# A change to a kernel

A Trainium2 kernel in raw Bass. Each change is traced through the code before it is run; then its result is given, and at the end why.

## The inputs

From the reference program:

~~~python
D_MODEL = 1024
BATCH = 1
SEQ = 128
DEPTH = 1
DEC_BATCH = 1
DEC_SEQ = 1024
PAST_LEN = 128
GRID_W = 64
GLA_HEADS = 4
GLA_KEY = D_MODEL // 2
GLA_VAL = D_MODEL
GLA_DK = GLA_KEY // GLA_HEADS
GLA_DV = GLA_VAL // GLA_HEADS
GATE_RANK = 16
GLA_TAU = 16.0
GLA_CHUNK = 64
S5_WIDTH = D_MODEL
S5_GROUP = 16
S5_GROUPS = S5_WIDTH // S5_GROUP
S5_STATE = 64
S5_CHUNK = 128
LRU_WIDTH = 3 * D_MODEL // 2
LRU_BLOCK = 128
LRU_BLOCKS = LRU_WIDTH // LRU_BLOCK
LRU_CONV = 4
LRU_C = 8.0
MLP_HIDDEN = 4 * D_MODEL
ALPHA = (2.0 * DEPTH) ** 0.25
BETA = (8.0 * DEPTH) ** -0.25
IN_WIDTHS = (GLA_KEY, GLA_KEY, GLA_VAL, GLA_VAL, 2 * GATE_RANK, S5_WIDTH, LRU_WIDTH, LRU_WIDTH, 3 * D_MODEL)
IN_COLS = sum(IN_WIDTHS)
kernel_name = "hybrid_gla_s5_rglru_flow_step"
F32 = jnp.float32
~~~

The reference program's inputs, by name, type and shape:

~~~text
x_prompt: float32 [1, 128, 1024]
x_sample: float32 [1, 1024, 1024]
state_gla: float32 [1, 1, 2, 4, 128, 256]
state_s5_re: float32 [1, 1, 2, 64, 64]
state_s5_im: float32 [1, 1, 2, 64, 64]
state_lru: float32 [1, 1, 2, 1536]
c: float32 [1, 1024]
c_ctx: float32 [1024]
w_ada: float32 [1, 1024, 6144]
b_ada: float32 [1, 6144]
w_in: float32 [1, 1024, 10272]
gla_w_gate: float32 [1, 2, 16, 512]
gla_b_gate: float32 [1, 2, 512]
gla_norm_g: float32 [1, 1024]
s5_lam_re: float32 [1, 2, 64, 64]
s5_lam_im: float32 [1, 2, 64, 64]
s5_log_step: float32 [1, 2, 64]
s5_b_re: float32 [1, 64, 64, 16]
s5_b_im: float32 [1, 64, 64, 16]
s5_c_re: float32 [1, 64, 16, 64]
s5_c_im: float32 [1, 64, 16, 64]
s5_d: float32 [1, 1024]
s5_w_glu: float32 [1, 1024, 1024]
lru_conv_w: float32 [1, 4, 1536]
lru_conv_b: float32 [1, 1536]
lru_w_a: float32 [1, 2, 12, 128, 128]
lru_b_a: float32 [1, 2, 1536]
lru_w_i: float32 [1, 2, 12, 128, 128]
lru_b_i: float32 [1, 2, 1536]
lru_lam: float32 [1, 2, 1536]
w_br_gla: float32 [1, 1024, 1024]
w_br_s5: float32 [1, 1024, 1024]
w_br_lru: float32 [1, 1536, 1024]
w_out: float32 [1, 1024, 1024]
ln1_g: float32 [1, 1024]
ln1_b: float32 [1, 1024]
ln2_g: float32 [1, 1024]
ln2_b: float32 [1, 1024]
w_mlp_in: float32 [1, 1024, 4096]
w_mlp_out: float32 [1, 4096, 1024]
~~~

## The kernel

This version passes the check below. Parts that the changes do not touch are left out, as marked.

~~~python
from contextlib import ExitStack
import numpy as np
import concourse.bass as bass
from concourse import mybir
F32 = mybir.dt.float32
F32R = mybir.dt.float32r
I32 = mybir.dt.int32
ALU = mybir.AluOpType
ACT = mybir.ActivationFunctionType
P = 128
D = 1024
KD = D // P
# ... lines 13 to 38 left out
GROUPS = 64
S5P = 64
S5I = 16
SCH = 8
NCH = T // SCH
NCC = TC // SCH
NCS = TS // SCH
# ... lines 46 to 48 left out
UW = 1024
# ... lines 50 to 75 left out
        self.nc, self.ctx, self.dram = nc, ctx, dram
# ... lines 77 to 87 left out
class Stream:
    def __init__(self, core, ctx, name, raw_width=UW):
# ... lines 90 to 97 left out
        self.split_done = core.sem(f"{name}_split_done")
        self.proj_done = core.sem(f"{name}_proj_done")
        self.bank_free = [core.sem(f"{name}_bank_free{s}") for s in range(2)]
    def prime(self, sync):
        sync.sem_inc(self.split_done, 2)
# ... lines 103 to 105 left out
    def load(self, sync, u, par, src, width=UW):
        sync.wait_ge(self.split_done, u + 1)
        sync.dma_start(self.raw[par][:, 0:width], src).then_inc(self.raw_in[par], 16)
    def split(self, pool, u, par, q, groups_before, width=UW, used=None):
        pool.wait_ge(self.raw_in[par], 16 * q + 16)
        if used is None:
            pool.wait_ge(self.proj_done, groups_before + PROJ0)
        else:
            pool.wait_ge(used[0], used[1])
        w = slice(0, width)
        pool.tensor_tensor(self.hi[par][:, w], self.raw[par][:, w], self.core.zero.to_broadcast([P, width]),
                           ALU.add).then_inc(self.hi_done, 1)
        pool.wait_ge(self.hi_done, u + 1)
        pool.tensor_tensor(self.lo[par][:, w], self.raw[par][:, w], self.hi[par][:, w].bitcast(F32),
                           ALU.subtract).then_inc(self.split_done, 1)
    def split_hi(self, act, u, par, q, used):
        act.wait_ge(self.raw_in[par], 16 * q + 16)
        if used is not None:
            act.wait_ge(used[0], used[1])
        act.activation(self.hi[par][:], self.raw[par], ACT.Copy).then_inc(self.hi_done, 1)
    def split_lo(self, pool, u, par):
        pool.wait_ge(self.hi_done, u + 1)
        pool.tensor_tensor(self.lo[par][:], self.raw[par], self.hi[par][:].bitcast(F32),
                           ALU.subtract).then_inc(self.split_done, 1)
    def project(self, pe, u, par, q, rhi, rlo, set_=None, nk=KD, k0=0, wait_split=True, start=True, stop=True,
                free=None):
        set_ = par if set_ is None else set_
        if wait_split:
            pe.wait_ge(self.split_done, u + 3)
# ... lines 135 to 146 left out
def modulate_and_lru(core, hhi, hlo, mod):
    nc, dram = core.nc, core.dram
    with ExitStack() as ctx:
# ... lines 150 to 155 left out
        S = Stream(core, ctx, "lru")
# ... lines 157 to 186 left out
        it = [sb(f"it{d}", [P, T]) for d in range(2)]
# ... lines 188 to 191 left out
        (params_in, lw_in, lw_hi_done, lw_done, zero_done, z_done, c_done, dve_s, act_s, x_mm, x_free, y_mm,
         y_free, g_mm, g_free, conv_done, xh_done, xl_done, tanh_done, s_done, f_done, b_done, dir_done, y_done,
         y_out, fin_out) = (
            sem(n) for n in (
                "params_in", "lw_in", "lw_hi_done", "lw_done", "zero_done", "z_done", "c_done", "dve_s", "act_s",
                "x_mm", "x_free", "y_mm", "y_free", "g_mm", "g_free", "conv_done", "xh_done", "xl_done",
                "tanh_done", "s_done", "f_done", "b_done", "dir_done", "y_done", "y_out", "fin_out"))
# ... lines 199 to 206 left out
        with nc.Block() as block:
            @block.sync
            def _(sync):
                sync.sem_inc(S.split_done, 2)
# ... lines 211 to 231 left out
                def store_y(i):
                    sync.wait_ge(y_done, i + 1)
                    sync.dma_start(dram["y_lru"][i + 1], y[:]).then_inc(y_out, 16)
# ... lines 235 to 276 left out
                sync.wait_ge(y_out, 16 * LBLK)
            @block.gpsimd
            def _(pool):
# ... lines 280 to 284 left out
                S.split_lo(pool, 0, 0)
                S.split_lo(pool, 1, 1)
                gates_lo(0)
                S.split_lo(pool, 2, 0)
                for i in range(LBLK):
                    if i + 1 < LBLK:
                        S.split_lo(pool, 2 * i + 3, 1)
                    if i + 2 < LBLK:
                        S.split_lo(pool, 2 * i + 4, 0)
# ... lines 294 to 296 left out
            def _(pe):
                def band(u, b, out):
                    cols = slice(b * BW, (b + 1) * BW)
                    if b == 0:
                        pe.wait_ge(S.split_done, u + 3)
# ... lines 302 to 353 left out
            def _(act):
                def unit_hi(u):
                    if u < 2 * LBLK:
                        if u >= 2:
                            act.wait_ge(x_mm if u % 2 == 0 else y_mm, NB * (u // 2))
                        S.split_hi(act, u, u % 2, u // 2, None)
# ... lines 360 to 390 left out
                def sigmoids(i, first, count):
                    for g in range(first, first + count):
# ... lines 393 to 396 left out
                        dst = rt[d] if q % 2 == 0 else it[d]
                        col = (PC_BA if q % 2 == 0 else PC_BI) + d
                        act.wait_ge(g_mm, GN * i + g + 1)
                        act.activation(dst[:, b * BW:(b + 1) * BW], core.bank[5 + g % 3][:, 0:BW], ACT.Sigmoid,
# ... lines 401 to 461 left out
            def _(dve):
# ... lines 463 to 519 left out
                def combine(i):
                    for d, at_t in ((0, TC - 1), (1, 0)):
                        st.mark(dve.tensor_copy(fin[:, d, i:i + 1], ht[d][:, at_t:at_t + 1]))
                    if i:
                        dve.wait_ge(y_out, 16 * i)
# ... lines 525 to 583 left out
def gla(core, hhi, hlo):
    nc, dram = core.nc, core.dram
    with ExitStack() as ctx:
# ... lines 587 to 591 left out
        S = Stream(core, ctx, "gla")
# ... lines 593 to 624 left out
        y_out = [sem(f"y_out{b}") for b in range(NB)]
# ... lines 626 to 724 left out
        with nc.Block() as block:
            @block.sync
            def _(sync):
                sync.sem_inc(S.split_done, 2)
# ... lines 729 to 738 left out
                def store_y(h, j):
# ... lines 740 to 742 left out
                    sync.dma_start(dram["y_gla"][2 * h + 2 + w][:, cols], o[h % 2][:, w, cols]).then_inc(y_out[b], 16)
# ... lines 744 to 776 left out
                for b in range(NB):
                    sync.wait_ge(y_out[b], 32 * HEADS)
# ... lines 779 to 781 left out
            def _(pool):
# ... lines 783 to 787 left out
                for u in range(len(UNITS)):
                    S.split_lo(pool, u, u % 2)
            @block.tensor
            def _(pe):
                def band(n):
                    u, b = divmod(n, NB)
                    if b == 0:
                        pe.wait_ge(S.split_done, u + 3)
# ... lines 796 to 903 left out
            def _(act):
                st = Chain(act, act_s)
                def unit_hi(u):
                    if u < len(UNITS):
                        if u >= 2:
                            act.wait_ge(band_mm, NB * (u - 1))
                        S.split_hi(act, u, u % 2, u // 2, None)
# ... lines 911 to 1033 left out
            def _(dve):
# ... lines 1035 to 1063 left out
                def collect(h, s):
                    d, n = STEPS[s]
                    dve.wait_ge(o_mm, NSTEP * h + s + 1)
                    if d == 0 and n % NB == 0 and h >= 2:
                        dve.wait_ge(y_out[n // NB], 32 * (h - 1))
# ... lines 1069 to 1074 left out
                def advance(h, s):
# ... lines 1076 to 1083 left out
                    for c in range(2):
                        dst = end_state(s, c)
                        if dst is None:
# ... lines 1087 to 1091 left out
                        if src is None:
                            st(dve.tensor_copy(dst[:], update_psum(s, c)))
                        else:
                            st(dve.scalar_tensor_tensor(dst[:], src[:], dec[d][:, 2 * n + half:2 * n + half + 1],
# ... lines 1096 to 1219 left out
G4 = 4
NBT = GROUPS // G4
LAGS = SCH + 1
KW = SCH * S5I
def s5_and_gates(core, hhi, hlo):
    nc, dram = core.nc, core.dram
    with ExitStack() as ctx:
# ... lines 1227 to 1237 left out
        LAST = NBT
        RESET = (NCC, NCS)
        S = Stream(core, ctx, "s5")
        pww = [sb(f"pww{c}", [P, GROUPS, SCH]) for c in "ri"]
# ... lines 1242 to 1251 left out
        up = [g[:].rearrange("p (s c) -> p s c", s=SCH) for g in gate]
        with ExitStack() as early:
# ... lines 1254 to 1268 left out
            tabq = [tmp_sb(f"tabq{n}", [P, 2, 4 * G4, NCH]) for n in range(2)]
            tabt = tmp_sb("tabt", [P, 2, 4 * G4, NCC * 4])
        wt = [sb(f"wt{c}", [P, G4 * P]) for c in "ri"]
        wtmp = sb("wtmp", [P, G4 * P])
        win = sb("win", [P, 2 * G4, P])
        HN = NCH + 2
        def out_weights(s):
            return [sb(f"ca{s}{c}", [P, G4 * LAGS * S5I]) for c in "ri"]
        def input_buffer(s):
            return sb(f"ub{s}", [P, G4, NCH])
        def table_buffer(s):
            return sb(f"tab{s}", [P, 2, G4, NCH])
        ca = [out_weights(0)]
        bblk = [[sb(f"bblk{s}{c}", [P, G4, 2 * S5I]) for c in "ri"] for s in range(2)]
        catmp = sb("catmp", [P, G4 * LAGS * S5I])
        ca += [out_weights(1)]
        rt = [sb(f"rot{n}", [P, G4, NCH]) for n in range(2)]
        coef = sb("coef", [P, G4, NCH])
        sb("s5_pad", [P, 8])
        ub, tab = [input_buffer(0)], [table_buffer(0)]
        hn = [sb(f"hn{s}", [P, 2, G4, HN]) for s in range(2)]
        wias = [sb(f"wia{s}", [P, G4, P]) for s in range(2)]
        ub += [input_buffer(s) for s in (1, 2)]
        tab += [table_buffer(1)]
        yb = [sb(f"yb{s}", [P, G4, NCH]) for s in range(2)]
        kst = [sb(f"kst{s}", [32, G4, KW]) for s in range(2)]
        v = sb("s5v", [P, 2, G4, NCH])
        (lam_in, p_in, act_p, trig, dve_s, pw_done, pq_done, bb_done, lag_mm, lag_done, lag_out, tab_done, tab_in0, tab_in1,
         band_done, band_free, item_done, item_free, w_done, w_free, wt_done, ca_done, pool_s, coef_done, bblk_done,
         scan_done, rot_done, fin_s, hn_done, kd_out, y_out0, y_out1, fin_out, const_done) = (
            sem(n) for n in (
                "lam_in", "p_in", "act_p", "trig", "dve_s", "pw_done", "pq_done", "bb_done", "lag_mm", "lag_done", "lag_out",
                "tab_done", "tab_in0", "tab_in1", "band_done", "band_free", "item_done", "item_free", "w_done", "w_free",
# ... lines 1302 to 1309 left out
        tab_in, y_out = [tab_in0, tab_in1], [y_out0, y_out1]
# ... lines 1311 to 1316 left out
        def v3(ap, a):
            return ap.rearrange("p (g a i) -> p g a i", g=G4, a=a)
# ... lines 1319 to 1326 left out
        T_ITEM, K_ITEM, Y_ITEM = [0], [], []
        count = 2
        for n in range(LAST + 1):
            if n + 1 < NBT:
                T_ITEM.append(count)
                count += 2
            if n < NBT:
                K_ITEM.append(count)
                count += 1
            if n:
                Y_ITEM.append(count)
                count += 2
        with nc.Block() as block:
            @block.sync
            def _(sync):
# ... lines 1342 to 1358 left out
                def load_u(n):
                    sync.wait_ge(u_st[(n // 2) % 2], 16 * (n // 4 + 1))
                    for s in range(SCH):
                        src = dram["u_d"][n * G4 * S5I:(n + 1) * G4 * S5I].rearrange("(g j) s c -> j g s c", j=S5I)[:, :, s, :]
# ... lines 1363 to 1369 left out
                def store_tab(q):
                    sync.wait_ge(tab_done, q + 1)
                    dst = dram["s5_tab"][4 * q:4 * q + 4].rearrange("b p x g c -> p x b (g c)")
                    src = tabq[q % 2][:].rearrange("p x (b g) c -> p x b (g c)", b=4)
                    for x in range(2):
                        sync.dma_start(dst[:, x], src[:, x]).then_inc(tab_out[q % 2], 16)
# ... lines 1376 to 1378 left out
                    load_unit(m)
                    store_u(m - 2)
                load_unit(UNITS_U - 1)
                store_tab(0)
                sync.wait_ge(lag_done, 1)
                sync.dma_start(dram["kd"].rearrange("(b g) j d i -> (g j) b d i", g=P // S5I)[:, :, SCH - 1, :],
                               lag0[:]).then_inc(lag_out, 16)
                store_u(UNITS_U - 3)
                load_unit(UNITS_U)
                store_u(UNITS_U - 2)
                load_unit(UNITS_U + 1)
                store_tab(1)
                load_unit(UNITS_U + 2)
                store_u(UNITS_U - 1)
                load_unit(UNITS_U + 3)
                store_tab(2)
                sync.wait_ge(tab_out[0], 64)
                load_u(0)
                load_tab(0)
                load_unit(UNITS_U + 4)
                store_tab(3)
                sync.wait_ge(tab_out[1], 64)
                sync.wait_ge(lag_out, 16)
                sync.sem_inc(const_done, 1)
                def units_from(n):
                    first = [b for s in range(4) for b in bands(n, s)]
                    return [b // NB + 2 for b in first if b % NB == 0 and b // NB + 2 < UNITS]
                for n in range(LAST + 1):
                    for u in units_from(n):
                        load_unit(u)
                    if n + 1 < NBT:
                        if n >= 2:
                            sync.wait_ge(item_done, Y_ITEM[n - 2] + 1 + 1)
                        load_u(n + 1)
                        if n >= 1:
                            sync.wait_ge(rot_done, n)
                        load_tab(n + 1)
                    if n < NBT:
                        sync.wait_ge(item_free, K_ITEM[n] + 1)
                        kd = dram["kd"][n * G4:(n + 1) * G4].rearrange("g j d i -> j g (d i)")
                        ks = kst[n % 2]
                        sync.dma_start(kd[:, :, SCH * S5I:(2 * SCH - 1) * S5I],
                                       ks[0:S5I, :, 0:(SCH - 1) * S5I]).then_inc(kd_out, 16)
                        sync.dma_start(kd[:, :, 0:(SCH - 1) * S5I],
                                       ks[S5I:2 * S5I, :, S5I:SCH * S5I]).then_inc(kd_out, 16)
# ... lines 1424 to 1430 stand in the diff
                        sync.wait_ge(kd_out, 32 * n + 32)
                        if n >= 2:
                            sync.wait_ge(item_done, Y_ITEM[n - 2] + 1 + 1)
                        for s in range(SCH):
                            d0 = (SCH - 1 - s) * S5I
                            sync.dma_start(wias[n % 2][s * S5I:(s + 1) * S5I], kd[:, :, d0:d0 + P]).then_inc(wia_in[n % 2], 16)
                sync.wait_ge(fin_s, 2 * NBT)
                sync.dma_start(dram["new_s5"], fins[:]).then_inc(fin_out, 16)
                sync.wait_ge(fin_out, 16)
                for s in range(2):
                    sync.wait_ge(y_out[s], 128 * (NBT // 2))
                    sync.wait_ge(gate_out[s], 16 * (UNITS_G // 2))
            @block.gpsimd
            def _(pool):
                st = Chain(pool, pool_s)
                def input_weights(n):
                    gs = slice(n * G4, (n + 1) * G4)
                    if n == 0:
                        pool.wait_ge(tab_done, 1)
                        pool.wait_ge(pq_done, 4)
                    else:
                        pool.wait_ge(item_done, T_ITEM[n - 1] + 1 + 1)
                    w4 = [v3(wt[c][:], SCH) for c in range(2)]
                    x4 = v3(wtmp[:], SCH)
                    wsb = [pww[c][:, gs, :].unsqueeze(3).to_broadcast([P, G4, SCH, S5I]) for c in range(2)]
                    bbb = [bb[c][:, gs, :].unsqueeze(2).to_broadcast([P, G4, SCH, S5I]) for c in range(2)]
                    st.mark(pool.tensor_tensor(w4[0], wsb[0], bbb[0], ALU.mult))
                    st(pool.tensor_tensor(x4, wsb[1], bbb[1], ALU.mult))
                    st(pool.tensor_tensor(w4[0], w4[0], x4, ALU.subtract))
                    st.mark(pool.tensor_tensor(w4[1], wsb[0], bbb[1], ALU.mult))
                    st(pool.tensor_tensor(x4, wsb[1], bbb[0], ALU.mult))
                    st(pool.tensor_tensor(w4[1], w4[1], x4, ALU.add))
                    pool.sem_inc(wt_done, 1)
                def splits(bs):
                    for b in bs:
                        if b % NB == NB - 1 and b // NB + 2 < UNITS:
                            S.split_lo(pool, b // NB + 2, b // NB % 2)
                st(pool.memset(mask[:], 1.0))
                st(pool.memset(mask[:, 0:1], 0.0))
                st(pool.memset(mask[H1, RESET[0]:RESET[0] + 1], 0.0))
                st(pool.memset(mask[H2, RESET[1]:RESET[1] + 1], 0.0))
                for u in range(2):
                    S.split_lo(pool, u, u)
                splits(range(BANDS_U))
                input_weights(0)
                splits(range(BANDS_U, BANDS_U + LEAD))
                for n in range(LAST + 1):
# ... lines 1478 to 1481 left out
                    if n + 2 < NBT:
# ... lines 1483 to 1486 left out
            def _(pe):
                def band(n):
                    u, b = divmod(n, NB)
                    par = u % 2
                    if b == 0:
                        pe.wait_ge(S.split_done, u + 3)
# ... lines 1493 to 1502 left out
                def item(k):
                    if k >= 2:
                        pe.wait_ge(item_free, k - 1)
# ... lines 1506 to 1514 left out
                def inputs(n):
                    pe.wait_ge(item_free, T_ITEM[n] + 1 + 1)
# ... lines 1517 to 1519 left out
                    for g in range(G4):
# ... lines 1521 to 1527 left out
                def lag_blocks(n):
# ... lines 1529 to 1533 left out
                    for g in range(G4):
# ... lines 1535 to 1538 left out
                def outputs(n):
# ... lines 1540 to 1543 left out
                    for x in range(2):
                        bk = item(Y_ITEM[n] + x)
# ... lines 1546 to 1569 left out
                for n in range(LAST + 1):
                    if n < NBT:
# ... lines 1572 to 1574 left out
                    if n + 1 < NBT:
# ... lines 1576 to 1578 left out
                    if n < NBT:
# ... lines 1580 to 1587 left out
            def _(act):
# ... lines 1589 to 1593 left out
                for u in range(2):
                    S.split_hi(act, u, u, 0, (band_done, 3 * u))
# ... lines 1596 to 1598 left out
                def ahead(n):
                    u, b = divmod(n, NB)
                    if b == NB - 1 and u + 2 < UNITS:
                        S.split_hi(act, u + 2, u % 2, u // 2 + 1, (band_done, 3 * (u + 2)))
                def input_powers(c):
                    act.activation(pww[c][H1, :, ::-1], pw[c][H1, 0:SCH, :].rearrange("p l g -> p g l"), ACT.Copy)
                    act.activation(pww[c][H2], pw[c][H2, 0:SCH, :].rearrange("p l g -> p g l"), ACT.Copy).then_inc(pq_done, 1)
                def output_powers(c):
                    act.activation(pq[c][H1], pw[c][H1].rearrange("p l g -> p g l"), ACT.Copy)
                    act.activation(pq[c][H2, :, 0:1], pw[c][H2, 0:1, :].rearrange("p l g -> p g l"), ACT.Copy)
                    act.activation(pq[c][H2, :, SCH:0:-1], pw[c][H2, 1:LAGS, :].rearrange("p l g -> p g l"),
                                   ACT.Copy).then_inc(pq_done, 1)
                def evac_u(n):
# ... lines 1612 to 1615 left out
                    nb = BW // SCH
                    act.activation(up[u % 2][:, :, b * nb:(b + 1) * nb],
                                   core.bank[n % 2][:, 0:BW].rearrange("p (c s) -> p s c", s=SCH),
# ... lines 1619 to 1636 left out
                def evac_t(n):
                    for x in range(2):
                        k = T_ITEM[n] + x
                        act.wait_ge(item_done, k + 1)
                        act.activation(win[:, 4 * x:4 * x + 4, :], core.bank[2 + k % 2][:, :].rearrange("p (a m) -> p a m", a=4),
                                       ACT.Copy).then_inc(item_free, 1)
                def evac_k(n):
# ... lines 1644 to 1649 left out
                    act.activation(kst[n % 2][:], core.bank[2 + k % 2][0:2 * S5I, :].rearrange("p (g a) -> p g a", a=KW),
                                   ACT.Copy).then_inc(item_free, 1)
                def resets(n):
                    gs = slice(n * G4, (n + 1) * G4)
# ... lines 1654 to 1660 left out
                def evac_y(n):
                    if n >= 2:
                        act.wait_ge(y_out[n % 2], 128 * (n // 2))
                    for x in range(2):
                        k = Y_ITEM[n] + x
                        act.wait_ge(item_done, k + 1)
                        act.activation(yb[n % 2][:, 2 * x:2 * x + 2, :],
                                       core.bank[2 + k % 2][:, 0:2 * NCH].rearrange("p (g c) -> p g c", c=NCH),
                                       ACT.Gelu_apprx_tanh).then_inc(item_free, 1)
                def decay(n):
                    if n:
                        act.wait_ge(scan_done, n)
                    for g in range(G4):
                        ins = act.activation(coef[:, g, :], mask[:], ACT.Copy, scale=m8[:, n * G4 + g:n * G4 + g + 1])
                    ins.then_inc(coef_done, 1)
                def b_blocks(n):
                    gs = slice(n * G4, (n + 1) * G4)
                    for c in range(2):
                        act.activation(bblk[n % 2][c][H1, :, 0:S5I], bb[c][H1, gs, :], ACT.Copy)
                        ins = act.activation(bblk[n % 2][c][H2, :, S5I:2 * S5I], bb[c][H2, gs, :], ACT.Copy)
                    ins.then_inc(bblk_done, 1)
                for b in range(BANDS_U):
                    evac_u(b)
                    if b == 6:
                        act.wait_ge(pw_done, 1)
                        act.wait_ge(p_in, 16 * 11)
                    if b in (6, 7):
                        input_powers(b - 6)
                    if b in (9, 10):
                        output_powers(b - 9)
                for b in range(BANDS_U, BANDS_U + LEAD - HELD):
                    evac_gate(b)
                act.wait_ge(tab_done, 1)
                act.wait_ge(pool_s, 4)
                evac_t(0)
                act.wait_ge(blk_clear, 1)
                b_blocks(0)
                for b in range(BANDS_U + LEAD - HELD, BANDS_U + LEAD):
                    evac_gate(b)
                act.wait_ge(tab_done, 4)
                decay(0)
                for n in range(LAST + 1):
                    for b in bands(n, 0):
                        evac_gate(b)
                    if n + 1 < NBT:
                        evac_t(n + 1)
                    for b in bands(n, 1):
                        evac_gate(b)
                    if n:
                        resets(n - 1)
                    if n < NBT:
                        evac_k(n)
                        if n + 1 < NBT:
                            b_blocks(n + 1)
                    for b in bands(n, 2):
                        evac_gate(b)
                    if n + 1 < NBT:
                        decay(n + 1)
                    if n:
# ... lines 1720 to 1725 stand in the diff
                TT, TS_, STT = dve.tensor_tensor, dve.tensor_scalar, dve.scalar_tensor_tensor
                M, A_, SB = ALU.mult, ALU.add, ALU.subtract
                re, im = lam[:, 0, :], lam[:, 1, :]
                s_ = sm
                dve.wait_ge(lam_in, 16 * 6)
                dve.wait_ge(act_p, 1)
                st(TT(s_[1], re, s_[0], M))
                dve.sem_inc(trig, 1)
                ROUND = 1.5 * 2.0 ** 23
                C1, C2 = 6.28125, 0.0019350051879882812
                C3 = 2 * np.pi - C1 - C2
                st(TT(s_[2], im, s_[0], M))
                st(TS_(s_[5], s_[2], 1 / (2 * np.pi), ROUND, M, A_))
                st(TS_(s_[5], s_[5], ROUND, None, SB))
                for cst in (C1, C2, C3):
                    st(STT(s_[2], s_[5], -float(cst), s_[2], M, A_))
                st(TS_(s_[2], s_[2], 3.1415925, -3.1415925, ALU.min, ALU.max))
                dve.sem_inc(trig, 1)
                dve.wait_ge(act_p, 4)
                st(TT(s_[4], s_[4], s_[4], M))
                st(TS_(s_[4], s_[4], -2.0, 1.0, M, A_))
                st.mark(dve.memset(pw[0][:, 0, :], 1.0))
                st.mark(dve.memset(pw[1][:, 0, :], 0.0))
                st.mark(TT(pw[0][:, 1, :], s_[1], s_[4], M))
                st(TT(pw[1][:, 1, :], s_[1], s_[3], M))
                ar, ai = pw[0][:, 1, :], pw[1][:, 1, :]
                st.mark(TT(s_[0], re, re, M))
                st(TT(s_[2], im, im, M))
                st(TT(s_[0], s_[0], s_[2], A_))
                st.mark(dve.reciprocal(s_[0], s_[0]))
                st(TS_(s_[5], ar, 1.0, None, SB))
                st.mark(TT(s_[2], s_[5], re, M))
                st(TT(s_[6], ai, im, M))
                st(TT(s_[2], s_[2], s_[6], A_))
                st(TT(s_[6], s_[2], s_[0], M))
                st.mark(TT(s_[2], ai, re, M))
                st(TT(s_[7], s_[5], im, M))
                st(TT(s_[2], s_[2], s_[7], SB))
                st(TT(s_[7], s_[2], s_[0], M))
                for base, lo, cnt in ((1, 1, 1), (2, 1, 2), (4, 1, 4)):
                    pr = pw[0][:, base:base + 1, :].to_broadcast([P, cnt, GROUPS])
                    pi = pw[1][:, base:base + 1, :].to_broadcast([P, cnt, GROUPS])
                    xr, xi = pw[0][:, lo:lo + cnt, :], pw[1][:, lo:lo + cnt, :]
                    orr, oi = pw[0][:, base + lo:base + lo + cnt, :], pw[1][:, base + lo:base + lo + cnt, :]
# ... lines 1770 to 1794 left out
                def squared(dst, src):
                    st.mark(TT(sq[:], src, src, M))
                    st(STT(dst[:, 1, :], src[:, 0, :], 2.0, src[:, 1, :], M, M))
                    st(TT(dst[:, 0, :], sq[:, 0, :], sq[:, 1, :], SB))
                def unit(dst, src):
# ... lines 1800 to 1802 left out
                    st(TT(dst, src, sq[:, 0:1, :].to_broadcast([P, 2, GROUPS]), M))
# ... lines 1804 to 1841 left out
                for q in range(4):
                    gs = slice(4 * G4 * q, 4 * G4 * (q + 1))
                    NG = 4 * G4
# ... lines 1845 to 1848 left out
                    for k in range(8):
                        n = 2 ** k
                        cnt = min(n, NCH - n)
                        dst = tq[:, :, :, n:n + cnt]
# ... lines 1853 to 1855 left out
                        st.mark(TT(dst, tq[:, :, :, 0:cnt], mc, M))
                        st(TT(x, tq[:, ::-1, :, 0:cnt], ms, M))
                        st(TT(dst, dst, x, A_))
# ... lines 1859 to 1872 left out
                def output_weights(n):
                    gs = slice(n * G4, (n + 1) * G4)
                    if n >= 2:
                        dve.wait_ge(item_done, Y_ITEM[n - 2] + 1 + 1)
                    c4 = [v3(x[:], LAGS) for x in ca[n % 2]]
                    x4 = v3(catmp[:], LAGS)
                    cqb = [pq[c][:, gs, :].unsqueeze(3).to_broadcast([P, G4, LAGS, S5I]) for c in range(2)]
                    ccb = [cc[c][:, gs, :].unsqueeze(2).to_broadcast([P, G4, LAGS, S5I]) for c in range(2)]
# ... lines 1881 to 1887 left out
                def states(n):
                    gs = slice(n * G4, (n + 1) * G4)
# ... lines 1890 to 1910 left out
                    if n >= 2:
                        dve.wait_ge(item_done, Y_ITEM[n - 2] + 1 + 1)
# ... lines 1913 to 1921 left out
                for n in range(NBT):
# ... lines 1923 to 1926 left out
def merge_and_mlp(core, mod, x1):
    nc, dram = core.nc, core.dram
    with ExitStack() as ctx:
# ... lines 1930 to 1941 left out
        S = Stream(core, ctx, "mrg")
# ... lines 1943 to 1962 left out
        y_out = [sem(f"y_out{s}") for s in range(2)]
# ... lines 1964 to 2051 left out
        def turned(tile):
            return tile[:].rearrange("p (t c) -> p c t", t=SCH)
# ... lines 2054 to 2057 left out
        def fill_act(act, n, src=None, slot=None, f=None):
# ... lines 2059 to 2071 left out
            dst = yhi[:, slot, :]
            if len(src.shape) == 3:
                dst = dst.rearrange("p (c t) -> p c t", t=SCH)
            act.activation(dst, src, ACT.Copy).then_inc(hi_f, 1)
        def fill_dve(dve, n, src=None, slot=None, f=None):
# ... lines 2077 to 2081 left out
            if len(src.shape) == 3:
                lo, hi = (x.rearrange("p (c t) -> p c t", t=SCH) for x in (lo, hi))
            dve.tensor_tensor(lo, src, hi, ALU.subtract).then_inc(filled, 1)
        with nc.Block() as block:
            @block.sync
            def _(sync):
                S.prime(sync)
                sync.sem_inc(used, USED0)
                with sync.Fori(0, 4) as i:
# ... lines 2091 to 2105 left out
                for s in range(2):
                    sync.wait_ge(y_out[s], 16 * (KD // 2))
# ... lines 2108 to 2112 left out
                with sync.Fori(1, 4) as i:
# ... lines 2114 to 2119 left out
                for ph, w, src, t0, a0 in ((GLA_, "w_br_gla", "gates", 0, 2 * KD), (S5_, "w_br_s5", "gates", KD, 3 * KD)):
                    with sync.Fori(0, 4) as i:
# ... lines 2122 to 2124 left out
                            load_row(a0 + 2 * i + j, 2 * a0 + 4 * i + 2 * j)
                def load(u):
                    S.load(sync, u, u % 2, source(u))
                def load_x(m):
                    sync.wait_ge(filled, FILL[OUT] + m + 1)
                    sync.dma_start(x1[:, m, :], dram["x_t"][m]).then_inc(x_in[m], 16)
                load(U0)
                load(U0 + 1)
                sync.wait_ge(row_used, 2 * NLATE)
                sync.dma_start(pos_r, dram["pos_r"]).then_inc(pos_in, 16)
                sync.dma_start(pos_c, dram["pos_c"]).then_inc(pos_in, 16)
                for n, name in enumerate(("ln1_g", "ln1_b", "ln2_g", "ln2_b")):
                    sync.dma_start(lnp[:, n, :], dram[name]).then_inc(ln_in, 16)
                load(U0 + 2)
                load_x(4)
                load_x(5)
                load(U0 + 3)
                load_x(0)
                load_x(1)
                load(U0 + 4)
                load_x(2)
                load(U0 + 5)
                load_x(3)
                load_x(6)
                load(U0 + 6)
                load_x(7)
                for u in range(U0 + 7, END):
                    load(u)
                def store_y(b, k0, k1):
                    sync.dma_start(dram["y"].rearrange("k p t -> p k t")[:, k0:k1, band_cols(b)],
                                   x1[:, k0:k1, band_cols(b)]).then_inc(y_stored, 16)
                for b in range(NB):
                    sync.wait_ge(out_done, KD * b + KD // 2)
                    store_y(b, 0, KD // 2)
                    if b < NB - 1:
                        sync.wait_ge(out_done, KD * b + KD)
                        store_y(b, KD // 2, KD)
                sync.wait_ge(out_done, KD * NB - 2)
                store_y(NB - 1, KD // 2, KD - 2)
                sync.wait_ge(last_done, 2)
                store_y(NB - 1, KD - 2, KD)
                sync.wait_ge(y_stored, 32 * NB + 16)
            @block.gpsimd
            def _(pool):
# ... lines 2169 to 2175 stand in the diff
                    for j in range(2):
                        before = USED[LRU] + 24 * i + 12 * j
                        split(UNIT[LRU] + 4 * i + 2 * j, 0, 4 + 2 * i + j, before - 4)
                        split(UNIT[LRU] + 4 * i + 2 * j + 1, 1, 4 + 2 * i + j, before, 4 * P)
                for ph in (GLA_, S5_):
                    with pool.Fori(0, 4) as i:
                        for j in range(2):
                            extra = 4 if ph == GLA_ and j == 0 else 0
                            split(UNIT[ph] + 2 * i + j, j, UNIT[ph] // 2 + i, USED[ph] + 16 * i + 8 * j - 8 + extra)
                pool.wait_ge(row_used, 2 * NLATE)
                pool.memset(ones, 1.0 / D).then_inc(const_done, 1)
                for u in range(U0, END):
                    pool.wait_ge(S.hi_done, u + 1)
                    pool.tensor_tensor(WLO[SLOT[u]], S.raw[u % 2], WHI[SLOT[u]].bitcast(F32),
                                       ALU.subtract).then_inc(S.split_done, 1)
                for n in range(TAIL, len(VISITS)):
                    kind, i, m, b, u = VISITS[n]
                    if m == KD - 1:
                        continue
                    xs, xk = xsum[:, band_cols(b)], x1[:, m, band_cols(b)]
                    pool.wait_ge(dve_free, FREED[n][1])
                    if m == 1:
                        ins = pool.tensor_tensor(xs, x1[:, 0, band_cols(b)], xk, ALU.add)
                    elif m:
                        pool.wait_ge(tail_sum, (KD - 2) * b + m - 1)
                        ins = pool.tensor_tensor(xs, xs, xk, ALU.add)
                    if m:
                        ins.then_inc(tail_sum, 1)
            @block.tensor
            def _(pe):
                def tile_product(ph, i, j):
                    order = ORDER[ph]
                    pe.wait_ge(S.bank_free[j], 12 * ph + 3 * i + 3)
                    for k, slot in enumerate(order):
                        if ph == LRU:
                            u, par, kk = UNIT[ph] + 4 * i + 2 * j + k // 8, k // 8, k % 8
                        else:
                            u, par, kk = UNIT[ph] + 2 * i + j, j, k
                        if kk == 0:
                            pe.wait_ge(S.split_done, u + 3)
                        pe.wait_ge(filled, FILL[ph] + k + 1)
                        for b in range(NB):
                            out = core.bank[3 * j + b][:, 0:BW]
                            cols = slice(b * BW, (b + 1) * BW)
# ... lines 2220 to 2224 left out
                for ph in range(OUT):
                    with pe.Fori(0, 4) as i:
# ... lines 2227 to 2229 left out
                def ready(n):
                    kind, i, x, b, u = VISITS[n]
                    if u not in seen:
                        seen.add(u)
                        pe.wait_ge(S.split_done, u + 3)
# ... lines 2235 to 2258 left out
                            pe.wait_ge(alo_done, EVAC[i, HG - 1, b])
                        products(n, range(HG), 0, HG - 1, HG * (x % 2), yhi[:, KD:], ylo[:, KD:])
                    else:
                        products(n, range(KD), 0, KD - 1, 0, yhi, ylo)
                def mean(q, b):
                    pe.wait_ge(xs_done, q + 1)
                    pe.matmul(core.bank[6][:, 0:BW], ones, xsum[:, band_cols(b)], start=True, stop=True).then_inc(mean_mm, 1)
                def variance(q):
                    pe.wait_ge(qs_done, q + 1)
                    pe.matmul(core.bank[7][:, 0:BW], ones, qs, start=True, stop=True).then_inc(var_mm, 1)
                pe.wait_ge(const_done, 2)
                ready(0)
                products(0, range(KD - 1), 0, KD - 1, 0, yhi, ylo)
                ready(1)
                products(1, range(KD - 1), 0, KD - 1, 0, yhi, ylo)
                products(0, [KD - 1], 0, KD - 1, 0, yhi, ylo)
                products(1, [KD - 1], 0, KD - 1, 0, yhi, ylo)
                for n in range(2, NB * KD):
                    visit(n)
                    if n >= KD and n % KD == 0:
                        mean(n // KD - 1, n // KD - 1)
                    if n >= KD and n % KD == 3:
                        variance(n // KD - 1)
                first = NB * KD
                for n in range(first, len(VISITS) - NB * KD):
                    visit(n)
                    if n == first:
                        mean(2, 2)
                    if n == first + 3:
                        variance(2)
                for n in range(len(VISITS) - NB * KD, len(VISITS)):
                    visit(n)
                    kind, i, m, b, u = VISITS[n]
                    if b and m == 1:
                        mean(NB + b - 1, b - 1)
                    if b and m == 7:
                        variance(NB + b - 1)
                mean(2 * NB - 1, NB - 1)
                variance(2 * NB - 1)
            @block.scalar
            def _(act):
                def issue_s5(k):
                    act.dma_start(yin[k % 4][:], dram["y_d"][k * P:(k + 1) * P].rearrange("p t c -> p (t c)")).then_inc(yin_in[k % 4], 16)
                for k in range(4):
# ... lines 2303 to 2308 stand in the diff
                        issue_s5(k + 2)
                    act.wait_ge(yin_in[k % 4], 16 * (k // 4 + 1))
                    fill_act(act, None, turned(yin[k % 4]), k, k)
                act.wait_ge(crow_in, 16)
                act.activation(crow, crow, ACT.Silu).then_inc(crow_silu, 1)
                for n in range(4):
                    act.wait_ge(filled, n + 5)
                    issue(act, n)
                for m in range(KD):
                    if m < 2:
                        act.wait_ge(filled, KD)
                    else:
                        act.wait_ge(y_out[m % 2], 16 * (m // 2))
                    act.wait_ge(used, USED0 + USED[GLU] + 8 * (m + 1))
                    for b in range(NB):
                        act.activation(gt[m % 2][:, b * BW:(b + 1) * BW], core.bank[3 * (m % 2) + b][:, 0:BW],
                                       ACT.Sigmoid).then_inc(S.bank_free[m % 2], 1)
                    if m < 4:
                        fill_act(act, m)
                    if m == 4:
                        act.wait_ge(filled, KD + 4)
                        issue(act, 7)
                    if m == KD - 1:
                        for n in range(4, 9):
                            fill_act(act, n)
                    act.wait_ge(glu_done, m + 1)
                    act.dma_start(dram["y_s5"][m], gt[m % 2][:]).then_inc(y_out[m % 2], 16)
                for n in range(9, 12):
                    fill_act(act, n)
                for n in range(12, 28):
                    fill_act(act, n)
                def unit_hi(u):
                    act.wait_ge(S.raw_in[u % 2], 16 * (u // 2) + 16)
                    if u < U0 + 6:
                        act.wait_ge(used, USED0 + USED[OUT] - (8 if u == U0 else 0))
                    else:
                        before = [w for w in range(U0, u) if SLOT[w] == SLOT[u]]
                        done = LAST_USE[before[-1]] if before else AT["in", NHG - 1, HG - 1, NB - 1]
                        act.wait_ge(vis_mm, done + 1)
                    act.activation(WHI[SLOT[u]], S.raw[u % 2], ACT.Copy).then_inc(S.hi_done, 1)
                def units_after(n):
                    for u in sorted(HI_AFTER):
                        if HI_AFTER[u] == n:
                            unit_hi(u)
                def mix(n):
# ... lines 2354 to 2423 left out
                    mix(n)
                    b, x = divmod(n, KD)
                    if b == 2 and x == 0:
                        high(0, (6, 7))
                    if b and x == 0:
                        square(b - 1, b - 1)
                    if b and x == 3:
                        rstd(b - 1)
                    if b and x >= 5:
                        high(b - 1, (2 * x - 10, 2 * x - 9))
                first = NB * KD
                for n in range(first, AT["out", 0, 0, 0]):
                    evac_in(n)
                    if n == first:
                        high(1, (6, 7))
                        square(2, 2)
                    if n == first + 3:
                        rstd(2)
                        for k in range(KD):
                            high(2, (k,))
                    if first + 5 <= n < first + 5 + NB:
                        for k in range(KD):
                            residual(n - first - 5, k)
                for n in range(AT["out", 0, 0, 0], len(VISITS)):
                    kind, i, x, b, u = VISITS[n]
                    if kind == "in":
                        evac_in(n)
                        continue
                    units_after(n)
                    if i == NHG - 1 and b:
                        if b == 2 and x < 2:
                            for k in range(4 * x, 4 * x + 4):
                                final(0, k)
                        if x == 1:
                            square(NB + b - 1, b - 1)
                        if x == 7:
                            rstd(NB + b - 1)
                square(2 * NB - 1, NB - 1)
                for k in range(2):
                    final(1, k)
                rstd(2 * NB - 1)
                for k in range(2, KD):
                    final(1, k)
                for k in range(KD - 2):
                    final(NB - 1, k)
# ... lines 2469 to 2474 stand in the diff
                for m in range(KD):
                    if m == KD - 1:
                        for n in range(4, 8):
                            fill_dve(dve, n)
                    dve.wait_ge(S.bank_free[m % 2], 3 * (m // 2) + 6)
                    gm = gt[m % 2][:]
                    tmp = x1[:, m % 2, :]
                    st(dve.tensor_tensor(tmp, yhi[:, m, :].bitcast(F32), ylo[:, m, :].bitcast(F32), ALU.add))
                    dve.tensor_tensor(gm, gm, tmp, ALU.mult).then_inc(glu_done, 1)
                    dve.wait_ge(glu_done, m + 1)
                    if m < 4:
                        fill_dve(dve, m)
                for n in range(8, 12):
                    fill_dve(dve, n)
                def dots(a):
                    if a == 0:
                        dve.wait_ge(crow_silu, 1)
                    dve.wait_ge(row_in, 16 * a + 16)
                    for c in range(2):
                        dve.scalar_tensor_tensor(junk, wrow, 1.0, crow[:, c * D:(c + 1) * D], ALU.mult, ALU.mult,
                                                 accum_out=dot[:, a, c:c + 1]).then_inc(row_used, 1)
                        dve.wait_ge(row_used, 2 * a + c + 1)
                def modulation():
                    dve.wait_ge(bada_in, 16)
                    st(dve.tensor_tensor(mod[:, NMOD1:6 * KD, :], dot[:], bada[:].unsqueeze(2).to_broadcast([P, NLATE, 2]), ALU.add))
                    st(dve.tensor_scalar(mod[:, 4 * KD:5 * KD, :], mod[:, 4 * KD:5 * KD, :], 1.0, None, ALU.add))
                def norm_vectors():
                    dve.wait_ge(ln_in, 64)
                    st.mark(dve.tensor_scalar(ga, lnp[:, 0, :], ALPHA, None, ALU.mult))
                    st.mark(dve.tensor_scalar(ba, lnp[:, 1, :], ALPHA, None, ALU.mult))
                    st.mark(dve.tensor_tensor(gmod, mod[:, 4 * KD:5 * KD, :], lnp[:, 0, :].unsqueeze(2).to_broadcast([P, KD, 2]), ALU.mult))
                    st(dve.tensor_tensor(bmod, mod[:, 4 * KD:5 * KD, :], lnp[:, 1, :].unsqueeze(2).to_broadcast([P, KD, 2]), ALU.mult))
                    st(dve.tensor_tensor(bmod, bmod, mod[:, 3 * KD:4 * KD, :], ALU.add))
                    dve.sem_inc(ln_made, 1)
                def gated(ph, m):
                    k = len(ORDER[ph])
                    par = m % 2
                    dve.wait_ge(used, USED0 + USED[ph] + k * (m + 1))
                    dve.wait_ge(gt_in[par], 16 * (4 * (ph - 1) + m // 2 + 1))
                    for b in range(NB):
                        cols = slice(b * BW, (b + 1) * BW)
                        bk, dst, g = core.bank[3 * par + b][:, 0:BW], x1[:, m, cols], gt[par][:, cols]
                        if ph == LRU:
                            ins = dve.tensor_tensor(dst, bk, g, ALU.mult)
                            ins.then_inc(S.bank_free[par], 1)
                        else:
                            st(dve.tensor_tensor(g, bk, g, ALU.mult))
                            dve.tensor_tensor(dst, dst, g, ALU.add).then_inc(S.bank_free[par], 1)
# ... lines 2523 to 2689 left out
def build(nc, dram):
    with ExitStack() as ctx:
# ... lines 2692 to 2699 left out
        x1 = ctx.enter_context(nc.sbuf_tensor("x1", [P, KD, T], F32))
# ... lines 2701 to 2786 left out
SCRATCH = {"gates": (3 * KD, P, T), "y_lru": (LBLK + 1, P, T), "y_gla": (KD + 2, P, T), "y_s5": (KD, P, T),
           "u_d": (D, SCH, NCH), "y_d": (D, SCH, NCH),
           "s5_tab": (NBT, P, 2, G4, NCH), "kd": (GROUPS, S5I, 2 * SCH - 1, S5I)}
# ... lines 2790 to 2794 left out
    arrays, dram = {}, {}
    for name, a in layout(inputs).items():
        arrays[f"in_{name}"] = a
        dram[name] = nc.dram_tensor(f"in_{name}", a.shape, mybir.dt.from_np(a.dtype), kind="ExternalInput").ap()
    for name, shape in SCRATCH.items():
        dram[name] = nc.dram_tensor(f"mid_{name}", shape, F32, kind="Internal").ap()
    for name, shape in OUTPUTS.items():
        dram[name] = nc.dram_tensor(f"out_{name}", shape, F32, kind="ExternalOutput").ap()
# ... lines 2803 to 2809 left out
~~~

## The check

Each version is built for the chip and then run in the instruction-level simulator with its race detector on. The run must end, and the outputs must be finite and agree with the reference within bounds. A version can fail by a data race, a semaphore race, a deadlock, NaN or inf, wrong values, a read of memory that it has not written, or a refusal by the build. The simulator fills memory that was never written with NaN and refuses most reads of bytes that still belong to an earlier tile.

## Change 1, to the kernel above

~~~diff
--- before.py
+++ after.py
@@ -1424,7 +1424,7 @@
                     if n:
                         sync.wait_ge(item_free, Y_ITEM[n - 1] + 1 + 1)
                         m = n - 1
-                        for t in range(SCH):
+                        for t in range(SCH if m < NBT - 1 else SCH // 2):
                             dst = dram["y_d"][m * G4 * S5I:(m + 1) * G4 * S5I].rearrange("(g i) t c -> i g t c", i=S5I)[:, :, t, :]
                             sync.dma_start(dst, yb[m % 2][t * S5I:(t + 1) * S5I]).then_inc(y_out[m % 2], 16)
                     if n < NBT:
@@ -1720,6 +1720,11 @@
                         evac_y(n - 1)
                     for b in bands(n, 3):
                         evac_gate(b)
+                m = NBT - 1
+                act.wait_ge(item_free, Y_ITEM[m] + 1 + 1)
+                for t in range(SCH // 2, SCH):
+                    dst = dram["y_d"][m * G4 * S5I:(m + 1) * G4 * S5I].rearrange("(g i) t c -> i g t c", i=S5I)[:, :, t, :]
+                    act.dma_start(dst, yb[m % 2][t * S5I:(t + 1) * S5I]).then_inc(y_out[m % 2], 16)
             @block.vector
             def _(dve):
                 st = Chain(dve, dve_s)
@@ -2169,7 +2174,8 @@
                 pool.memset(eps[:], LN_EPS).then_inc(const_done, 1)
                 def split(u, par, q, used_at, width=UW):
                     S.split(pool, u, par, q, None, width, (used, used_at + USED0))
-                with pool.Fori(0, 4) as i:
+                split(1, 1, 0, 0)
+                with pool.Fori(1, 4) as i:
                     for j in range(2):
                         split(2 * i + j, j, i, 16 * i + 8 * j - 8)
                 with pool.Fori(0, 4) as i:
@@ -2303,6 +2309,7 @@
                     issue_s5(k)
                 act.dma_start(crow, dram["crow"].rearrange("c d -> (c d)").partition_broadcast(P)).then_inc(crow_in, 16)
                 act.dma_start(bada[:], dram["bada"][:, NMOD1:6 * KD]).then_inc(bada_in, 16)
+                S.split_hi(act, 0, 0, 0, None)
                 for k in range(KD):
                     if k >= 2 and k + 2 < KD:
                         act.wait_ge(filled, k - 1)
@@ -2469,6 +2476,7 @@
             @block.vector
             def _(dve):
                 st = Chain(dve, dve_s)
+                S.split_lo(dve, 0, 0)
                 for k in range(KD):
                     dve.wait_ge(yin_in[k % 4], 16 * (k // 4 + 1))
                     fill_dve(dve, None, turned(yin[k % 4]), k, k)
~~~

### Trace

1. Hunks in order.
   - Hunk 1: in `s5_and_gates`, sync stores only `t` 0..3 of `y_d` for the last block, `m = NBT - 1`.
   - Hunk 2: the ACT queue stores `t` 4..7 of that block from `yb[m % 2]`, incrementing `y_out[m % 2]`.
   - Hunk 3: in `merge_and_mlp`, Pool peels off `i = 0` of the first split loop. It keeps only unit 1, `split(1, 1, 0, 0)`, and then runs `Fori(1, 4)`.
   - Hunk 4: ACT does `S.split_hi(act, 0, 0, 0, None)`, touching `raw[0]`, `hi[0]` and `hi_done`.
   - Hunk 5: DVE does `S.split_lo(dve, 0, 0)`, touching `raw[0]`, `hi[0]`, `lo[0]`, `hi_done` and `split_done`.

2. Hunk 1, counts. `NBT = GROUPS // G4 = 16`. At n=1, m=0 and `range(8)` is kept; at n=8, m=7, likewise 8. At n=16, m=15 and the range is 4. `y_out[1]` gets 7 blocks × 128 = 896, then 4 × 16 = 64 from sync and 64 from ACT, which is 1024. The closing wait is `128 * (NBT // 2)` = 1024, the full total, so no subset meets it. The count closes.

3. Hunk 2, ordering. Does the ACT DMA read `yb[1]` before its Gelu has landed? Issue order on the ACT queue would not prove completion, but `act.wait_ge(item_free, Y_ITEM[m] + 1 + 1)` stands first. Block 15's Y pair is the last of the items, and the activation increments `item_free` on completion; sync uses the same threshold. Rows `t * S5I` for t=4..7 are 64..127, disjoint from sync's 0..63, and the DRAM slices differ in `t`. An ACT-issued plain copy is legal HWDGE. Sync waits for the whole sum before its block ends. No earlier `evac_y` wait mixes these increments: the last, at n=15, asks for 128 × 7 = 896 and precedes the new DMAs. This closes.

4. Hunk 3, trips. The old loop gave unit 0 `used_at` -8 and unit 1 `used_at` 16·0+8·1-8 = 0. The peeled call passes 0, so the wait is `used >= USED0`. Sync supplies exactly that with `sync.sem_inc(used, USED0)`. At i=1, j=0 it is unit 2, parity 0, q=1, `used_at` 8; at i=3, j=1 it is unit 7, `used_at` 48. No unit is lost. Pool now starts with unit 1: `wait_ge(raw_in[1], 16)`, write `hi[1]`, `then_inc(self.hi_done, 1)`, `wait_ge(hi_done, 2)`, write `lo[1]`, `split_done` +1.

5. Hunk 4, operands. ACT waits `raw_in[0] >= 16` and copies `raw[0]` to `hi[0]`, width 1024, the same width as Pool's default. The dropped `used` threshold was `USED0 - 8`, which precedes any matmul use in this phase. The four `issue_s5`, `crow` and `bada` DMAs are issued earlier on ACT, so its wait delays nothing that the load needs. Legal. The increment is `hi_done` +1.

6. Hunk 5: who meets DVE's wait? `split_lo(dve, 0, 0)` runs `wait_ge(self.hi_done, 1)`. Two first increments now exist: ACT's for unit 0 and Pool's for unit 1. In the passing code Pool alone made both, with unit 0's awaited before unit 1 was issued. Is Pool's unit 1 held behind ACT's unit 0 now? Its first waits are `raw_in[1] >= 16` and `used >= USED0`, and neither depends on ACT. Two loads are primed together by `split_done = 2`, and the Trainium skill's DMA page states that completion is not FIFO per issuing engine, so `raw_in[1]` may even come first. Nothing printed orders the two `hi_done` increments. The value 1 can therefore mean only `hi[1]` is written, and DVE would then read `hi[0]` unwritten or stale. This is a wait that different increments can meet.

7. `split_done` has the same shape. Pool's `lo[1]` follows `hi_done >= 2`, but not DVE's `lo[0]`. From the primed 2, either can bring it to 3. PE for unit 0 waits `u + 3` = 3, and sync's load of unit 2 into `raw[0]` waits `u + 1` = 3. Pool's increment alone could release both: PE reading `lo[0]` before it is written, and a DMA overwriting `raw[0]` under DVE's subtract. Unit 1's wait for 4 needs both increments and is sound.

8. Deadlock: Pool's wait for 2 needs ACT, ACT needs only `raw_in[0]`, and DVE needs one increment. All proceed and the totals match. Later units regain single-producer order from unit 2: its `hi_done` wait of 3 follows Pool's own passage of 2.

9. Ranking. The ambiguous `hi_done >= 1` wait is met first and exists on every schedule, since both increments are unordered; the `split_done >= 3` waits follow. Data races on `hi[0]`, `lo[0]` and `raw[0]` are their consequences. On a kindly timed run values may be right, but a race detector should report the semaphore race. The forecast is a semaphore race in `merge_and_mlp`.

Verdict before the run: it fails with a semaphore race (chance of passing: 5 in 100).

### Result

The version failed with a semaphore race.

~~~text
SemaphoreRace: Pool (I-16556) increments semaphore 102:stage4_mrg_hi_done from 1 to 2 and is not ordered after DVE (I-24691)'s wait for it >= 1, which can be met by Activation (I-23411) (incremented it to 1) and also by this update: on hardware the wait may pass after either.
~~~

## Trying a fix

Steps 6 and 7 found it: Pool (I-16556) raises hi_done from 1 to 2, unordered against ACT (I-23411)'s increment that DVE (I-24691) awaits. Pool must follow ACT on hi_done and DVE on split_done; one wait for split_done at 3 supplies both.

~~~diff
--- before.py
+++ after.py
@@ -2175,4 +2175,5 @@
                 def split(u, par, q, used_at, width=UW):
                     S.split(pool, u, par, q, None, width, (used, used_at + USED0))
+                pool.wait_ge(S.split_done, 3)
                 split(1, 1, 0, 0)
                 with pool.Fori(1, 4) as i:
~~~

From the primed 2, only DVE's `lo[0]` can bring split_done to 3 while Pool stands at the wait, and DVE itself follows ACT. Both of Pool's unit 1 increments then come after those that the waits for 1 and 3 count. Neither ACT nor DVE visibly needs Pool before this, so no cycle is expected. Totals stay the same. The remaining risk is in left-out load and matmul lines. Chance of passing: 88 in 100.

The patched version passed the check.

The run confirms that the patch closes the reported race and that no other fault shows in the simulator; the patched version was not run on a chip. It cures the fault and keeps all five hunks. It orders a little more than needed: Pool's write of `hi[1]` now also waits for DVE's subtract, so that overlap is given up. The moved `y_d` stores passed only together with the rest.

## Why change 1 failed

The rule: for a wait for at least a count, an increment that the wait did not count is safe when it is ordered after the wait, or after the increments that were counted. Pool's for unit 1 was neither.

In the passing kernel Pool made both increments, with its wait for `hi_done` >= `u + 1` between them.

A chip would be harmed on an unlucky order (not run): DVE would subtract with `hi[0]` unwritten. The Trainium skill's overview, "Trainium Architecture — The Big Picture", says that engines synchronize only through semaphores.

The trace in hindsight. The forecast was right, and step 6 decided it. Recounted, the numbers hold: 896 + 64 + 64 = 1024 on `y_out[1]`, `used_at` -8, 0, 8 and 48, and 2 + 1 = 3 on `split_done`. One claim of step 7 is likely too strong: before PE reads `lo[0]`, `tile_product` also runs `pe.wait_ge(filled, FILL[ph] + k + 1)`, and DVE issues the fills that increment `filled` after its `split_lo`. How far that protects `lo[0]` rests on left-out values of `FILL`. The early load of unit 2 into `raw[0]` remains possible on the printed lines. Step 5's equal widths rest partly on left-out buffer lines. Step 7's second fault is not in the message; the patched version lacks it, because Pool waits for 3 before starting unit 1. Its pass also agrees with steps 2, 3 and 8: the moved stores and the counts stood in the check.

To carry over. When increments of one counter come to be made by more than one engine, check each wait on it for at least a count: an increment that the wait does not count is safe when it is ordered after the wait, or after the increments that it counts. Either order is enough.
